# A change to a kernel

A Trainium2 kernel in raw Bass. Each change is traced through the code before it is run; then its result is given, and at the end why.

## The inputs

From the reference program:

~~~python
D_MODEL = 1024
BATCH = 1
SEQ = 1024
DEPTH = 2
GRID_W = 64
CTX_LEN = 256
HEAD_DIM = 64
ROPE_THETA = 10000.0
Q_BLOCK = 128
RMS_EPS = 1e-6
SUBLN_EPS = 1e-5
A_HEADS = D_MODEL // (2 * HEAD_DIM)
A_KV_HEADS = A_HEADS // 4
A_WIDTH = A_HEADS * HEAD_DIM
A_KV_WIDTH = A_KV_HEADS * HEAD_DIM
A_COLS = A_WIDTH + 2 * A_KV_WIDTH
B_HEADS = D_MODEL // (2 * HEAD_DIM)
B_WIDTH = B_HEADS * HEAD_DIM
RWKV_W_LORA = 64
RWKV_A_LORA = 64
RWKV_V_LORA = 32
RWKV_G_LORA = 128
RWKV_GN_EPS = 64e-5
DECAY_SCALE = math.exp(-0.5)
B_SPLITS = (B_WIDTH, 2 * B_WIDTH, 3 * B_WIDTH, 3 * B_WIDTH + RWKV_W_LORA,
            3 * B_WIDTH + RWKV_W_LORA + RWKV_A_LORA)
B_COLS = 3 * B_WIDTH + RWKV_W_LORA + RWKV_A_LORA + RWKV_G_LORA
EVEN_COLS = A_COLS + B_COLS
C_HEADS = D_MODEL // (2 * HEAD_DIM)
C_QK = C_HEADS * 2 * HEAD_DIM
ODD_COLS = 2 * C_QK + C_HEADS * 2 * HEAD_DIM
N_GROUPS = 4
EXPERTS_PER_GROUP = 8
N_EXPERTS = N_GROUPS * EXPERTS_PER_GROUP
TOP_K = 2
EXPERT_BLOCK = 128
~~~

The reference program's inputs, by name, type and shape:

~~~text
x: float32 [1, 1024, 1024]
c: float32 [1, 1024]
ctx: float32 [1, 256, 1024]
c_ctx: float32 [1024]
mod_w: float32 [2, 1024, 6144]
mod_b: float32 [2, 6144]
ev_w_in: float32 [1, 1024, 2560]
ev_w_out: float32 [1, 1024, 1024]
ev_q_gain: float32 [1, 64]
ev_k_gain: float32 [1, 64]
ev_mu_prev: float32 [1, 1792]
ev_mu_next: float32 [1, 1792]
ev_w0: float32 [1, 2, 512]
ev_w2: float32 [1, 2, 64, 512]
ev_a0: float32 [1, 2, 512]
ev_a2: float32 [1, 2, 64, 512]
ev_g2: float32 [1, 128, 512]
ev_k_k: float32 [1, 512]
ev_k_a: float32 [1, 512]
ev_r_k: float32 [1, 8, 64]
ev_gn_w: float32 [1, 512]
ev_gn_b: float32 [1, 512]
ev_v0: float32 [0, 512]
ev_v1: float32 [0, 512, 32]
ev_v2: float32 [0, 32, 512]
od_w_in: float32 [1, 1024, 3072]
od_w_out: float32 [1, 1024, 1024]
od_lq1: float32 [1, 64]
od_lk1: float32 [1, 64]
od_lq2: float32 [1, 64]
od_lk2: float32 [1, 64]
od_subln: float32 [1, 128]
moe_w_grp: float32 [2, 1024, 4]
moe_b_grp: float32 [2, 4]
moe_w_rt: float32 [2, 1024, 32]
moe_b_rt: float32 [2, 32]
moe_w_gate: float32 [2, 32, 1024, 512]
moe_w_up: float32 [2, 32, 1024, 512]
moe_w_down: float32 [2, 32, 512, 1024]
final_gain: float32 [1024]
~~~

## The kernel

This version passes the check below. Parts that the changes do not touch are left out, as marked.

~~~python
import math
from contextlib import ExitStack
import numpy as np
import concourse.bass as bass
from concourse import mybir
F32 = mybir.dt.float32
F32R = mybir.dt.float32r
U32 = mybir.dt.uint32
I32 = mybir.dt.int32
ALU = mybir.AluOpType
ACT = mybir.ActivationFunctionType
AX = mybir.AxisListType
ds = bass.ds
P = 128
D = 1024
KT = D // P
SEQ, CTX = 1024, 256
TOK = SEQ + CTX
NT = TOK // P
CT = CTX // P
HD = 64
# ... lines 22 to 24 left out
AH, AKV = 8, 2
AW, AKW = AH * HD, AKV * HD
A_COLS = AW + 2 * AKW
BH = 8
BW = BH * HD
# ... lines 30 to 32 left out
NG, EPG, NE = 4, 8, 32
EH = D // 2
MODS = 6 * D
# ... lines 36 to 40 left out
    def sb(self, name, shape, dt=F32):
        return self.ctx.enter_context(self.nc.sbuf_tensor(f"{self.tag}_{name}", shape, dt))
    def ps(self, name, shape=(P, 512), dt=F32):
        return self.ctx.enter_context(self.nc.psum_tensor(f"{self.tag}_{name}", list(shape), dt))
    def sem(self, name):
        self.mine.append(self.nc.alloc_semaphore(f"{self.tag}_{name}"))
        return self.mine[-1]
# ... lines 48 to 51 left out
    def __init__(self, sem, base=0):
        self.sem, self.base, self.n = sem, base, 0
    def did(self, ins, by=1):
        ins.then_inc(self.sem, by)
        self.n += by
        return self.base + self.n
def mods_phase(nc, sems, d, rows_):
    RING, NCH = 4, MODS // 512
# ... lines 60 to 64 left out
        rows = s.sb("rows", [34, 2, MODS])
        w = s.sb("w", [P, RING, KT, 512])
        acc = [s.ps(f"acc{u}") for u in range(RING // 2)]
        cond_in, bias_in, sil_done, out_done = s.sem("cond_in"), s.sem("bias_in"), s.sem("sil_done"), s.sem("out")
        w_in = [s.sem(f"w_in{u}") for u in range(RING)]
# ... lines 70 to 122 left out
def norm_phase(nc, sems, tag, d, layer, which, src, hT, ident_dram, rows_out=None, first=0):
# ... lines 124 to 126 left out
        ident = s.sb("ident", [P, P])
# ... lines 128 to 132 left out
        ss = s.sb("ss", [P, 2])
# ... lines 134 to 136 left out
        tr = [[s.ps(f"tr{u}{b}") for b in range(2)] for u in range(2)]
        const_in, eps_set, scale_done = s.sem("const_in"), s.sem("eps_set"), s.sem("scale_done")
        x_in = [s.sem(f"x_in{u}") for u in range(4)]
# ... lines 140 to 163 left out
                def body(j, n, par, cond):
                    for u in range(2):
                        sp.wait_ge(x_free, 2 * n + u + 1)
                        sp.dma_start(x[:, 2 * par + u, :], src[ds(j * (2 * P) + u * P, P), :]).then_inc(x_in[2 * par + u], 16)
# ... lines 168 to 237 left out
                def body(j, n, par, cond):
                    for u in range(2):
                        pe.wait_ge(h_done, 2 * n + u + 1)
                        for b in range(2):
                            pe.wait_ge(tr_free, 4 * n + 2 * u + b + 1)
                            for k in range(4):
                                kk = 4 * b + k
                                last = nc.tensor.transpose(tr[u][b][:, k * P:(k + 1) * P], h[:, u, kk * P:(kk + 1) * P], ident[:, :])
                            last.then_inc(tr_done, 1)
# ... lines 247 to 257 left out
        wh, wl = s.sb("wh", [P, 2, KT, 2 * P], F32R), s.sb("wl", [P, 2, KT, 2 * P], F32R)
        o = s.sb("o", [P, 2, TOK])
        acc = [[s.ps(f"acc{u}{c}") for c in range(3)] for u in range(2)]
        w_in = [s.sem(f"w_in{u}") for u in range(2)]
        o_out = [s.sem(f"o_out{u}") for u in range(2)]
# ... lines 263 to 277 left out
                def body(i, more):
                    for u in range(U):
                        if u % 2 == 0:
                            pe.wait_ge(rest_done, 2 + 2 * i + u // 2 + 1)
                        pe.wait_ge(dve_ev, 2 * (U * i + u) + 2)
                        pe.wait_ge(act_ev, U * i + u + 1)
                        at = slice((u % 2) * P, (u % 2 + 1) * P)
                        for c, (t0, n) in enumerate(TCH):
                            for k in range(KT):
                                for x, (a, b) in enumerate(((wh, lead), (wh, rest), (wl, lead))):
                                    mm = nc.tensor.matmul(acc[u % 2][c][:, 0:n], a[:, u // 2, k, at], b[:, k, t0:t0 + n],
                                                          start=k == 0 and x == 0, stop=k == KT - 1 and x == 2)
                            mm.then_inc(mm_done, 1)
# ... lines 291 to 298 left out
                def body(i, more):
                    for u in range(U):
                        dve.wait_ge(o_out[u % 2], 16 * (2 * i + u // 2 + 1))
                        for c in (0, 2):
                            t0, n = TCH[c]
                            dve.wait_ge(mm_done, 3 * (U * (i + 1) + u) + c + 1)
                            nc.vector.tensor_copy(o[:, u % 2, t0:t0 + n], acc[u % 2][c][:, 0:n]).then_inc(dve_ev, 1)
                        if u % 2 == 1 and more:
                            split(i + 1, u // 2)
# ... lines 308 to 319 left out
                def body(i, more):
                    for u in range(U):
                        act.wait_ge(o_out[u % 2], 16 * (2 * i + u // 2 + 1))
                        t0, n = TCH[1]
                        act.wait_ge(mm_done, 3 * (U * (i + 1) + u) + 2)
                        nc.scalar.activation(o[:, u % 2, t0:t0 + n], acc[u % 2][1][:, 0:n], ACT.Copy).then_inc(act_ev, 1)
                        act.wait_ge(act_ev, 2 + U * i + u + 1)
                        act.wait_ge(dve_ev, 4 + 2 * (U * i + u) + 2)
                        act.dma_start(outT[ds(i * (U * P) + u * P, P), :], o[:, u % 2, :]).then_inc(o_out[u % 2], 16)
                        if u % 2 == 1 and more:
                            split(i + 1, u // 2)
# ... lines 331 to 336 left out
def qk_phase(nc, sems, tag, d, projT, tiles, vrows, V, gains=None):
    with ExitStack() as ctx:
        s = Scope(nc, ctx, sems, tag)
        cos, sin = s.sb("cos", [P, SEQ]), s.sb("sin", [P, SEQ])
        ident, ones = s.sb("ident", [P, P]), s.sb("ones", [P, P])
# ... lines 342 to 350 left out
        acc = [[s.ps(f"acc{u}{c}") for c in range(3)] for u in range(2)]
        tr = [s.ps(f"tr{b}") for b in range(2)]
        const_in, eps_set = s.sem("const_in"), s.sem("eps_set")
        x_in = [s.sem(f"x_in{u}") for u in range(2)]
        v_in = [s.sem(f"v_in{u}") for u in range(2)]
        o_out = [s.sem(f"o_out{u}") for u in range(2)]
# ... lines 357 to 375 left out
        with nc.Block() as block:
# ... lines 377 to 391 left out
                def body(n, u, src, dst, g):
                    sp.wait_ge(xn_done, 2 * n + u + 1)
                    for h, rows in enumerate(src):
                        q = P // len(src)
                        sp.dma_start(x[h * q:(h + 1) * q, u, :], rows).then_inc(x_in[u], 16)
# ... lines 397 to 403 left out
            def _(act):
# ... lines 405 to 407 left out
                def body(n, u, src, dst, g):
                    if gains is not None:
                        act.wait_ge(x_in[u], x_seen(g, n))
                        act.wait_ge(ss_done, 6 * n + 3 * u + 3)
                        nc.scalar.activation(sq[:, u, :], x[:, u, :], ACT.Square).then_inc(sq_done, 1)
                        for c, (t0, w) in enumerate(TCH):
                            act.wait_ge(ss_done, 6 + 6 * n + 3 * u + c + 1)
                            act.wait_ge(o_done, 2 * n + u + 1)
                            nc.scalar.activation(sd[:, u, t0:t0 + w], acc[u][c][:, 0:w], ACT.Sqrt, scale=1.0, bias=eps[:, 0:1]).then_inc(sd_done, 1)
                def store(n, u, src, dst, g):
                    act.wait_ge(o_done, 2 + 2 * n + u + 1)
                    act.dma_start(dst, xn[:, u, :]).then_inc(o_out[u], 16)
# ... lines 420 to 435 left out
                    def body(n, u, src, dst, g):
                        pe.wait_ge(sq_done, 2 * n + u + 1)
                        pe.wait_ge(sd_done, 6 * n + 3 * u + 3)
                        for c, (t0, w) in enumerate(TCH):
                            nc.tensor.matmul(acc[u][c][:, 0:w], ones[:, :], sq[:, u, t0:t0 + w], start=True, stop=True).then_inc(ss_done, 1)
# ... lines 441 to 457 left out
                def body(n, u, src, dst, g):
                    dve.wait_ge(o_out[u], 16 * (n + 1))
                    if gains is not None:
                        dve.wait_ge(sd_done, 6 + 6 * n + 3 * u + 3)
                        nc.vector.reciprocal(sd[:, u, :], sd[:, u, :]).then_inc(rs_done, 1)
                        dve.wait_ge(rs_done, 2 * n + u + 1)
                        nc.vector.scalar_tensor_tensor(out=xn[:, u, :], in0=x[:, u, :], scalar=gain[:, g:g + 1], in1=sd[:, u, :], op0=ALU.mult, op1=ALU.mult).then_inc(xn_done, 1)
                    else:
                        dve.wait_ge(x_in[u], x_seen(g, n))
                        nc.vector.tensor_scalar(xn[:, u, :], x[:, u, :], HD ** -0.5 if g == 0 else 1.0, None, ALU.mult).then_inc(xn_done, 1)
                    dve.wait_ge(xn_done, 2 + 2 * n + u + 1)
                    nc.vector.tensor_tensor(ra[:, u, :], xn[:, u, CTX:TOK], cos[:, :], ALU.mult).then_inc(ra_done, 1)
                    nc.vector.stream_shuffle(sh[:, u, :], xn[:, u, CTX:TOK], SWAP16).then_inc(sh_done, 1)
# ... lines 471 to 478 left out
                def body(n, u, src, dst, g):
                    pool.wait_ge(sh_done, 2 * n + u + 1)
                    nc.gpsimd.tensor_tensor(sh[:, u, :], sh[:, u, :], sin[:, :], ALU.mult).then_inc(rb_done, 1)
# ... lines 482 to 490 left out
def attn_phase(nc, sems, tag, d, qT, kmap, K, V, out, pairs, q0, nq, nk, diff):
    LAG = 2 if diff else 1
    RING = 2 * LAG
# ... lines 494 to 504 left out
    with ExitStack() as ctx:
        s = Scope(nc, ctx, sems, tag)
        ident = s.sb("ident", [P, P])
# ... lines 508 to 516 left out
        tr, acc = s.ps("tr"), s.ps("acc")
        const_in, q_zero, lam_step, lam_done, lam_exp = (s.sem(n) for n in ("const_in", "q_zero", "lam_step", "lam_done", "lam_exp"))
        q_in = [s.sem(f"q_in{u}") for u in range(2)]
        o_out = [s.sem(f"o_out{u}") for u in range(2)]
# ... lines 521 to 535 left out
        with nc.Block() as block:
# ... lines 537 to 601 left out
            def _(dve):
                if diff:
                    dve.wait_ge(const_in, 16 * 5)
                    st = Steps(lam_step)
                    for i in range(2):
                        dve.wait_ge(lam_step, st.did(nc.vector.tensor_tensor(lqk[:, 2 * i, :], lqk[:, 2 * i, :], lqk[:, 2 * i + 1, :], ALU.mult)))
                        at = st.did(nc.vector.reduce_sum(lam[:, i:i + 1], lqk[:, 2 * i, :], AX.X))
# ... lines 609 to 617 left out
                def combine(n, t):
# ... lines 619 to 621 left out
                    at = st.did(nc.vector.reciprocal(recip[:, u, :], total[:, u, :]))
                    dve.wait_ge(small, at)
                    at = st.did(nc.vector.scalar_tensor_tensor(out=mix[:, u:u + 1], in0=total[:, u, 0:1], scalar=lam[:, 6:7],
# ... lines 625 to 690 left out
GAP = TOK + 1
# ... lines 692 to 697 left out
        self.sem, self.names, self.n = sem, names, 0
    def did(self, name, ins):
        assert self.names[self.n] == name, (self.names[self.n], name)
        self.n += 1
        ins.then_inc(self.sem, 1)
    def wait(self, eng, name):
        eng.wait_ge(self.sem, self.names.index(name) + 1)
# ... lines 705 to 713 left out
    plan.did(tag, nc.vector.scalar_tensor_tensor(out=o, in0=x[:, 2:2 + GAP], scalar=mu[:, 1:2], in1=o, op0=ALU.mult, op1=ALU.add))
# ... lines 715 to 720 left out
def rwkv_shared_phase(nc, sems, d, projT, lora, gate):
    with ExitStack() as ctx:
# ... lines 723 to 726 left out
        zeroed, x_in, mu_in, out_done = (s.sem(n) for n in ("zeroed", "x_in", "mu_in", "out_done"))
        dv = Plan(s.sem("dve"), [f"{t}{i}" for t in ("lora", "gate") for i in SHIFT_STEPS])
# ... lines 729 to 754 left out
def rwkv_prep_phase(nc, sems, j, d, projT, lora, kr, bk, last, vflip, vtok, srk):
    with ExitStack() as ctx:
# ... lines 757 to 762 left out
        ones, ident = s.sb("ones", [P, P]), s.sb("ident", [P, P])
        ind = s.sb("ind", [P, 2])
        wl = s.sb("wl", [P, 4, P])
        restart = s.sb("restart", [P, 2, GAP])
        kk, nrm = s.sb("kk", [P, GAP]), s.sb("nrm", [P, GAP])
# ... lines 768 to 772 left out
        zeroed, x_in, c_in, v_out = (s.sem(n) for n in ("zeroed", "x_in", "c_in", "v_out"))
        K_K, K_A, R_K, W0, A0, ONE_KA = 0, 1, 2, 3, 5, 7
        parts = [(dr, which) for which in range(2) for dr in DIRS]
        dv = Plan(s.sem("dve"), [f"{t}{i}" for t in "vkr" for i in SHIFT_STEPS] + ["one_ka", "cum0", "df0", "cum1", "df1", "nmax", "rn", "kk"]
                  + [f"{n}{dr}" for dr in DIRS for n in ("f", "kd", "be", "kap", "rho", "last", "bet", "key")] + ["ksum", "rk0", "rk"])
        ac = Plan(s.sem("act"), ["vt0", "vt1", "vt2", "sq"] + [f"{'za'[w]}{dr}{c}" for dr, w in parts for c in range(3)]
                  + ["n0", "n1", "n2"] + [f"{n}{dr}" for dr in DIRS for n in ("pex", "pin", "inv")] + ["srk"])
        pp = Plan(s.sem("pe"), ["vt0", "vt1", "vt2", "n0", "n1", "n2"] + [f"{'za'[w]}{dr}{c}" for dr, w in parts for c in range(3)] + ["srk"])
# ... lines 781 to 921 left out
class Rounds:
    def __init__(self, sem, names):
        self.sem, self.names, self.n = sem, names, 0
    def did(self, name, ins):
        assert self.names[self.n % len(self.names)] == name, (self.names[self.n % len(self.names)], name)
        self.n += 1
        ins.then_inc(self.sem, 1)
    def wait(self, eng, name, m):
        eng.wait_ge(self.sem, len(self.names) * m + self.names.index(name) + 1)
LEVELS = range(1, 6)
def rwkv_scan_phase(nc, sems, j, d, kr, bk, last, vflip, yout):
    ROUNDS = NCK // 2
    CR = CTXCK // 2
    with ExitStack() as ctx:
        s = Scope(nc, ctx, sems, f"rs{j}")
        ident, levels = s.sb("ident", [P, P]), s.sb("levels", [P, 6, P])
        tri, first = s.sb("tri", [P, 2, 2, 2, P]), s.sb("first", [P, 2, 2, P])
# ... lines 939 to 944 left out
        X, Y, Z = (s.sb(n, [P, 2, 2, P]) for n in "XYZ")
# ... lines 946 to 951 left out
        c_in, zeroed, y_sum, y_out = (s.sem(n) for n in ("c_in", "zeroed", "y_sum", "y_out"))
# ... lines 953 to 961 left out
        ak = Rounds(s.sem("act_kr"), [f"kr{g}" for g in GS])
        pb = Rounds(s.sem("pe_seq"), [f"{n}{c}{dr}" for c in GS for n in "RUyd" for dr in DIRS])
        ab = Rounds(s.sem("act_seq"), [f"{n}{c}{dr}" for c in GS for n in "RUy" for dr in DIRS])
        vb = Rounds(s.sem("dve_seq"), [f"S{c}{dr}" for c in GS for dr in DIRS])
        gb = Rounds(s.sem("pool_seq"), [f"Sl{c}{dr}" for c in GS for dr in DIRS])
# ... lines 967 to 971 left out
        def rounds(eng, body):
# ... lines 973 to 981 left out
        with nc.Block() as block:
# ... lines 983 to 1032 left out
            def _(pe):
# ... lines 1034 to 1138 left out
                def products(m, par):
                    for g in GS:
                        gk.wait(pe, f"bk{g}", m)
                        ak.wait(pe, f"kr{g}", m)
                        if not (isinstance(m, int) and m == 0):
                            va.wait(pe, f"Z5{g}", m - 1)
                        for dr in DIRS:
                            x = nc.tensor.matmul(bankZ[g][:, dr * 256:(dr + 1) * 256], BK[:, g, dr, :, :].rearrange("p a t -> p (a t)"), KR[:, par, g, dr, :, :], start=True, stop=True)
                        pg.did(f"G{g}", x)
# ... lines 1148 to 1150 left out
            def _(act):
# ... lines 1152 to 1164 left out
                def body(m, par, inv, seq, ctx_inv, ctx_seq):
# ... lines 1166 to 1179 left out
                    def turned():
                        if not (isinstance(m, int) and m < 2):
                            pb.wait(act, "d11", m - 2)
                        for g in GS:
                            pa.wait(act, f"T{g}", m)
                            T = bankY[g][:, 0:256].rearrange("p (d t) -> p d t", d=2)
# ... lines 1186 to 1220 left out
            def _(dve):
                dve.wait_ge(c_in, 64)
                dve.wait_ge(zeroed, 2)
                def body(m, par, inv, seq, ctx_inv, ctx_seq):
# ... lines 1225 to 1245 left out
                    def take_product(l, g):
                        pa.wait(dve, f"L{l}a{g}", m)
                        at = bankY[g][:, 256:512] if l == 1 else bankZ[g][:, 0:256]
                        va.did(f"Z{l}{g}", nc.vector.tensor_copy(Z[:, g, :, :], at.rearrange("p (d t) -> p d t", d=2)))
                    def correct(l, g):
                        pa.wait(dve, f"L{l}b{g}", m)
                        corr = bankY[g][:, 256:512].rearrange("p (d t) -> p d t", d=2)
                        if l == 5:
                            va.did(f"X5{g}", nc.vector.tensor_tensor(Yf[:, par, g, :, :], Y[:, g, :, :], corr, ALU.subtract))
                        else:
                            va.did(f"X{l}{g}", nc.vector.tensor_tensor(X[:, g, :, :], X[:, g, :, :], corr, ALU.subtract))
# ... lines 1257 to 1284 left out
                rounds(dve, body)
# ... lines 1286 to 1289 left out
def pair_loop(eng, first, body):
    if first < CT:
        body(0, 0, 1)
    else:
        body(first // 2, 0, 0)
    with eng.Fori(first // 2 + 1, NT // 2) as i:
        body(i, i - first // 2, 0)
def is0(m):
    return isinstance(m, int) and m == 0
def readout_phase(nc, sems, d, y, gate, vtok, srk, out):
    with ExitStack() as ctx:
        s = Scope(nc, ctx, sems, "ro")
        g2, gnw, gnb = (s.sb(n, [P, BW]) for n in ("g2", "gnw", "gnb"))
        eps = s.sb("eps", [P, 1])
        x, sq, t, bonus, o = (s.sb(n, [P, 2, BW]) for n in ("x", "sq", "t", "bonus", "o"))
        gs = s.sb("gs", [P, 2, P])
        mean, var, sd, rs = (s.sb(n, [P, 2, BH]) for n in ("mean", "var", "sd", "rs"))
        acc = [s.ps(f"acc{u}") for u in range(2)]
        c_in, eps_set = s.sem("c_in"), s.sem("eps_set")
        x_in, o_out = [s.sem(f"x_in{u}") for u in range(2)], [s.sem(f"o_out{u}") for u in range(2)]
        US = range(2)
        dv = Rounds(s.sem("dve"), [f"{n}{u}" for n in ("sum", "mean", "cen", "var", "rs", "nrm", "out") for u in US])
        ac = Rounds(s.sem("act"), [f"{n}{u}" for n in ("sq", "sd") for u in US])
        po = Rounds(s.sem("pool"), [f"gs{u}" for u in US] + [f"bonus{u}" for u in US] + [f"{n}{u}" for n in ("w", "b", "sum") for u in US])
        pp = Rounds(s.sem("pe"), [f"g{u}" for u in US])
        heads = lambda z: z.rearrange("p (h c) -> p h c", c=HD)
        spread = lambda z: z.rearrange("p (h o) -> p h o", o=1).to_broadcast([P, BH, HD])
        rounds = NT // 2
        with nc.Block() as block:
            @block.sync
            def _(sp):
# ... lines 1321 to 1332 stand in the diff
                def body(i, m, cond):
                    c0 = i * (2 * P) + (0 if cond else 1)
                    for u in US:
                        if not is0(m):
                            pp.wait(pool, f"g{u}", m - 1)
                        po.did(f"gs{u}", nc.gpsimd.tensor_copy(gs[:, u, :], gate[:, ds(c0 + u * P, P)]))
                    for u in US:
                        if not is0(m):
                            po.wait(pool, f"sum{u}", m - 1)
                        po.did(f"bonus{u}", nc.gpsimd.tensor_tensor(heads(bonus[:, u, :]), vtok[:, ds(i * 2 + u, 1), :].rearrange("p o (h c) -> p (o h) c", c=HD),
                                                                    srk[:, ds(i * 2 + u, 1), :].rearrange("p o h -> p h o").to_broadcast([P, BH, HD]), ALU.mult))
                    for u in US:
                        dv.wait(pool, f"nrm{u}", m)
                        po.did(f"w{u}", nc.gpsimd.tensor_tensor(t[:, u, :], t[:, u, :], gnw[:, :], ALU.mult))
                    for u in US:
                        po.wait(pool, f"w{u}", m)
                        po.wait(pool, f"bonus{u}", m)
                        po.did(f"b{u}", nc.gpsimd.tensor_tensor(bonus[:, u, :], bonus[:, u, :], gnb[:, :], ALU.add))
                    for u in US:
                        po.wait(pool, f"b{u}", m)
                        po.did(f"sum{u}", nc.gpsimd.tensor_tensor(t[:, u, :], t[:, u, :], bonus[:, u, :], ALU.add))
                pair_loop(pool, 0, body)
            @block.tensor
            def _(pe):
                pe.wait_ge(c_in, 48)
                def body(i, m, _c):
                    for u in US:
                        po.wait(pe, f"gs{u}", m)
                        if not is0(m):
                            dv.wait(pe, f"out{u}", m - 1)
                        pp.did(f"g{u}", nc.tensor.matmul(acc[u][:, :], gs[:, u, :], g2[:, :], start=True, stop=True))
# ... lines 1364 to 1371 stand in the diff
                        dv.wait(act, f"cen{u}", m)
                        ac.did(f"sq{u}", nc.scalar.activation(sq[:, u, :], t[:, u, :], ACT.Square))
# ... lines 1374 to 1385 stand in the diff
                def body(i, m, _c):
                    for u in US:
                        dve.wait_ge(x_in[u], 16 * m + 16)
                        dv.did(f"sum{u}", nc.vector.reduce_sum(mean[:, u, :], heads(x[:, u, :]), AX.X))
                    for u in US:
                        dv.wait(dve, f"sum{u}", m)
                        dv.did(f"mean{u}", nc.vector.tensor_scalar(mean[:, u, :], mean[:, u, :], 1.0 / HD, None, ALU.mult))
                    for u in US:
                        dv.wait(dve, f"mean{u}", m)
                        dv.did(f"cen{u}", nc.vector.tensor_tensor(heads(t[:, u, :]), heads(x[:, u, :]), spread(mean[:, u, :]), ALU.subtract))
                    for u in US:
                        ac.wait(dve, f"sq{u}", m)
                        dv.did(f"var{u}", nc.vector.reduce_sum(var[:, u, :], heads(sq[:, u, :]), AX.X))
                    for u in US:
                        ac.wait(dve, f"sd{u}", m)
                        dv.did(f"rs{u}", nc.vector.reciprocal(rs[:, u, :], sd[:, u, :]))
                    for u in US:
                        dv.wait(dve, f"rs{u}", m)
                        dv.did(f"nrm{u}", nc.vector.tensor_tensor(heads(t[:, u, :]), heads(t[:, u, :]), spread(rs[:, u, :]), ALU.mult))
                    for u in US:
                        pp.wait(dve, f"g{u}", m)
                        po.wait(dve, f"sum{u}", m)
                        dve.wait_ge(o_out[u], 16 * m + 16)
                        dv.did(f"out{u}", nc.vector.tensor_tensor(o[:, u, :], t[:, u, :], acc[u][:, :], ALU.mult))
                pair_loop(dve, 0, body)
def outproj_phase(nc, sems, tag, d, layer, o_dram, w_dram, src, dst, first=0, subln=None):
    LAMBDA_INIT = 0.8 - 0.6 * math.exp(-0.3)
    US = range(2)
# ... lines 1414 to 1435 stand in the diff
        rounds = (NT - first) // 2
        with nc.Block() as block:
            @block.sync
            def _(sp):
                sp.dma_start(ident[:, :], d["ident"]).then_inc(c_in, 16)
                for c in range(2):
# ... lines 1442 to 1460 stand in the diff
                    pool.wait_ge(c_in, 16 * nc_in)
                    def body(i, m, _c):
                        for u in US:
                            dv.wait(pool, f"nrm{u}", m)
                            po.did(f"sub{u}", nc.gpsimd.tensor_tensor(heads(o[:, u, :]), heads(o[:, u, :]),
                                                                      sub[:, :].rearrange("p (o n) -> p o n", o=1).to_broadcast([P, CH, P]), ALU.mult))
                    pair_loop(pool, first, body)
# ... lines 1468 to 1497 stand in the diff
                    if pre:
# ... lines 1499 to 1521 stand in the diff
                if pre:
# ... lines 1523 to 1528 stand in the diff
                            ac.wait(dve, f"sq{u}", m)
                            dv.did(f"ss{u}", nc.vector.reduce_sum(ss[:, u, :], heads(t[:, u, :]), AX.X))
                        for u in US:
                            ac.wait(dve, f"sd{u}", m)
                            dv.did(f"rs{u}", nc.vector.reciprocal(rs[:, u, :], sd[:, u, :]))
# ... lines 1534 to 1539 stand in the diff
                            dv.did(f"g{b}{u}", nc.vector.tensor_tensor(t[:, u, b * 512:(b + 1) * 512], acc[u][b][:, :], gate[:, cond, b * 512:(b + 1) * 512], ALU.mult))
                        dve.wait_ge(x_in[u], 16 * m + 16)
                        for b in US:
                            dv.wait(dve, f"g{b}{u}", m)
                            dv.did(f"x{b}{u}", nc.vector.tensor_tensor(x[:, u, b * 512:(b + 1) * 512], t[:, u, b * 512:(b + 1) * 512], x[:, u, b * 512:(b + 1) * 512], ALU.add))
                pair_loop(dve, first, body)
BR = 64
NPM = (2 * TOK + NE * (BR - 1)) // BR // 2 + 1
NPT = NPM + 1
NBT = 2 * NPT
WR = 3
CAP = TOK // BR
T_NP, T_EXP, T_PEND, T_CODE = 0, 1, 1 + NE, 1 + 2 * NE
T_COLS = T_CODE + NPT
class Chain:
    def __init__(self, eng, sem):
        self.eng, self.sem, self.n = eng, sem, 0
    def did(self, ins):
        ins.then_inc(self.sem, 1)
        self.n += 1
        self.eng.wait_ge(self.sem, self.n)
def route_phase(nc, sems, tag, d, layer, hT, first, slot_dram, slots, gates, tok, table):
    T = NT - first
    TD = NG + NE
    with ExitStack() as ctx:
        s = Scope(nc, ctx, sems, tag)
        wr = s.sb("wr", [P, KT, TD])
        bias = s.sb("bias", [P, TD])
        ident, ones, before, iota = (s.sb(n, [P, P]) for n in ("ident", "ones", "before", "iota"))
        desc = s.sb("desc", [P, EPG])
        tokid = s.sb("tokid", [P, NT])
# ... lines 1571 to 1579 left out
        oh = s.sb("oh", [P, 2, T, EPG])
        OH = s.sb("OH", [P, 2, T, NE])
        A = s.sb("A", [P, T, NE])
# ... lines 1583 to 1590 left out
        acc = [s.ps(f"acc{c}") for c in range(3)]
        bankL, bankR, bankT = s.ps("bankL"), s.ps("bankR"), s.ps("bankT")
        c_in, w_in, lg_done, lt_done, l_done, tr_done, exp_in, exp_done = (s.sem(n) for n in (
            "c_in", "w_in", "lg_done", "lt_done", "l_done", "tr_done", "exp_in", "exp_done"))
# ... lines 1595 to 1598 left out
        with nc.Block() as block:
            @block.sync
            def _(sp):
                wv = lambda w: w.rearrange("(k p) n -> p k n", p=P)
                sp.dma_start(wr[:, :, 0:NG], wv(d["moe_w_grp"][layer])).then_inc(w_in, 16)
                sp.dma_start(wr[:, :, NG:TD], wv(d["moe_w_rt"][layer])).then_inc(w_in, 16)
                sp.dma_start(ident[:, :], d["ident"]).then_inc(c_in, 16)
# ... lines 1606 to 1628 left out
            def _(pe):
                pe.wait_ge(w_in, 32)
# ... lines 1631 to 1640 left out
                rows = A[:, :, :].rearrange("p t e -> p (t e)")
                nc.tensor.matmul(bankR[:, 0:T * NE], before[:, :], rows, start=True, stop=True).then_inc(rank_done, 1)
                nc.tensor.matmul(acc[0][:, 0:T * NE], ones[:, :], rows, start=True, stop=True).then_inc(rank_done, 1)
                pe.wait_ge(back_in, 16)
                nc.tensor.transpose(bankT[:, 0:NPT], back[:, :], ident[0:NPT, 0:NPT]).then_inc(back_t, 1)
            @block.scalar
            def _(act):
                for c, (t0, n) in enumerate(chunks):
                    act.wait_ge(lg_done, c + 1)
                    nc.scalar.activation(lgT[:, c * 512:c * 512 + n], acc[c][0:TD, 0:n], ACT.Copy).then_inc(lt_done, 1)
# ... lines 1651 to 1655 left out
            def _(dve):
# ... lines 1657 to 1672 left out
                dve.sem_inc(exp_in, 1)
# ... lines 1674 to 1683 left out
                dve.sem_inc(exp_in, 1)
# ... lines 1685 to 1694 left out
                dve.sem_inc(a_done, 1)
# ... lines 1696 to 1727 left out
                dve.sem_inc(slots_done, 1)
# ... lines 1729 to 1751 left out
def experts_phase(nc, sems, tag, d, layer, rows, yb, tok, table, fill):
    WCOLS = 2 * KT * EH + (EH // P) * D
    UP, DOWN = KT * EH, 2 * KT * EH
    HT = EH // P
    with ExitStack() as ctx:
        s = Scope(nc, ctx, sems, tag)
        ident = s.sb("ident", [P, P])
# ... lines 1759 to 1765 left out
        tr = [s.ps(f"tr{b}") for b in range(2)]
        bG, bU, bA = s.ps("bG"), s.ps("bU"), s.ps("bA")
        bY = [s.ps(f"bY{b}") for b in range(2)]
        c_in, idx_done, x_in, xtr, xT_done = (s.sem(n) for n in (
            "c_in", "idx_done", "x_in", "xtr", "xT_done"))
        w_in = [[s.sem(f"w_in{part}{u}") for u in range(WR)] for part in ("gate", "up", "down")]
# ... lines 1772 to 1779 left out
        with nc.Block() as block:
            @block.sync
            def _(sp):
                sp.dma_start(ident[:, :], d["ident"]).then_inc(c_in, 16)
                def fetch(u, e, tiles, part):
                    if tiles is not None:
                        sp.wait_ge((g_done, u_done, y_done)[part], (1, 1, 2)[part] * tiles)
                    name, at, kk, n = (("moe_w_gate", 0, KT, EH), ("moe_w_up", UP, KT, EH), ("moe_w_down", DOWN, HT, D))[part]
                    sp.dma_start(w[:, u * WCOLS + at:u * WCOLS + at + kk * n].rearrange("p (o k n) -> p o k n", o=1, n=n),
                                 wv(name)[:, ds(e, 1), :, :]).then_inc(w_in[part][u], 16)
                def arrived(u, times, part):
                    sp.wait_ge(w_in[part][u], 16 * times)
                    sp.sem_inc(w_ready[part], 1)
# ... lines 1793 to 1814 left out
                if fill:
                    with sp.Fori(0, n) as i:
                        sp.sem_inc(filled, 16)
                    sp.wait_ge(filled, 16 * NPT)
                    sp.sem_inc(ended, 1)
            @block.gpsimd
            def _(pool):
# ... lines 1822 to 1825 left out
                nc.gpsimd.indirect_dma_start(x[:, :], None, rows[:, :], bass.IndirectOffsetOnAxis(idx[:, 0:1], 0)).then_inc(x_in, 16)
                with pool.Fori(0, n) as i:
                    pool.wait_ge(x_in, 16 * i + 16)
# ... lines 1829 to 1831 left out
                    pool.sem_inc(go, 1)
                    nc.gpsimd.indirect_dma_start(x[:, :], None, rows[:, :], bass.IndirectOffsetOnAxis(idx[:, 0:1], 0)).then_inc(x_in, 16)
            @block.tensor
            def _(pe):
                pe.wait_ge(c_in, 16)
                n = load(pe, slice(T_NP, T_NP + 1), NPM)
                def turn(i, again):
                    pe.wait_ge(x_in, 16 * i + 16)
                    for b in range(2):
                        if again:
                            pe.wait_ge(xT_done, 2 * i - 1 + b)
                        for k in range(4):
                            t = nc.tensor.transpose(tr[b][:, k * P:(k + 1) * P], x[:, (4 * b + k) * P:(4 * b + k + 1) * P], ident[:, :])
                        t.then_inc(xtr, 1)
                turn(0, False)
                with pe.Fori(0, n) as i:
# ... lines 1848 to 1850 left out
                    def products(bank, stationary, tiles, offset, n, done):
                        for u in range(WR):
                            with pe.If(slot1 == u):
                                for k in range(tiles):
                                    nc.tensor.matmul(bank[0:BR, :], stationary[:, k, 0:BR], w[:, ds(slot0 + (offset + k * n), 512)],
                                                     start=k == 0, stop=k == tiles - 1)
                                    at = u * WCOLS + offset + k * n
                                    m = nc.tensor.matmul(bank[BR:P, :], stationary[:, k, BR:P], w[:, at:at + 512], start=k == 0, stop=k == tiles - 1)
                                m.then_inc(done, 1)
# ... lines 1860 to 1876 left out
            def _(act):
                n = load(act, slice(T_NP, T_NP + 1), NPM)
                act.sem_inc(ye_act, 1)
                act.sem_inc(y_out, 16)
                def turned(i):
                    for b in range(2):
                        act.wait_ge(xtr, 2 * i + b + 1)
                        nc.scalar.activation(xT[:, 4 * b:4 * b + 4, :], tr[b][:, :].rearrange("p (k t) -> p k t", k=4), ACT.Copy).then_inc(xT_done, 1)
                turned(0)
                with act.Fori(0, n) as i:
# ... lines 1887 to 1892 left out
                    nc.scalar.activation(y[:, 0:512], bY[0][:, :], ACT.Copy).then_inc(ye_act, 1)
# ... lines 1894 to 1897 left out
                act.sem_inc(ended, 1)
# ... lines 1899 to 1912 left out
def combine_phase(nc, sems, tag, d, layer, yb, src, dst, slots, gates, first=0, final_gain=None):
    US = range(2)
    fin = final_gain is not None
    with ExitStack() as ctx:
# ... lines 1917 to 1922 left out
        ss, sd, rs = (s.sb(n, [P, 2]) for n in ("ss", "sd", "rs"))
        gt = s.sb("gt", [P, 2, 2])
        c_in, eps_set = s.sem("c_in"), s.sem("eps_set")
        y_in, x_in, x_out = ([s.sem(f"{n}{u}") for u in US] for n in ("y_in", "x_in", "x_out"))
        po = Rounds(s.sem("pool"), [f"idx{u}" for u in US])
        dv = Rounds(s.sem("dve"), [f"{n}{u}" for u in US for n in ("g", "a", "b")] + [f"mod{u}" for u in US] + [f"x{u}" for u in US] + ([f"{n}{u}" for n in ("rs", "out") for u in US] if fin else []))
        ac = Rounds(s.sem("act"), [f"{n}{u}" for n in ("ss", "sd") for u in US])
        go = s.sem("go")
        last_name = "out" if fin else "x"
        rounds = (NT - first) // 2
# ... lines 1933 to 1939 left out
                def body(i, m, _c):
                    for u in US:
                        if not is0(m):
                            sp.wait_ge(x_out[u], 16 * m)
                        sp.dma_start(x[:, u, :], src[ds(i * (2 * P) + u * P, P), :]).then_inc(x_in[u], 16)
# ... lines 1945 to 1948 left out
                def body(i, m, cond):
                    for u in US:
                        if not is0(m):
                            pool.wait_ge(y_in[u], 32 * m)
                        po.did(f"idx{u}", nc.gpsimd.tensor_copy(idx[:, u, :, :], slots[:, :, ds(i * 2 + (u - first), 1)]))
                    for u in US:
                        po.wait(pool, f"idx{u}", m)
                        if not is0(m):
                            dv.wait(pool, f"b{u}", m - 1)
                        pool.sem_inc(go, 1)
                        for k in range(2):
                            nc.gpsimd.indirect_dma_start(yr[:, u, k, :], None, yb[:, :], bass.IndirectOffsetOnAxis(idx[:, u, k, :], 0)).then_inc(y_in[u], 16)
# ... lines 1961 to 2010 left out
def build(nc, d, out):
# ... lines 2012 to 2016 left out
    x0, x1, x2, x3 = (dram(f"x{i}_dram", (TOK, D)) for i in range(4))
# ... lines 2018 to 2031 left out
    def moe(layer, src_rows, dst, first, gain):
        with ExitStack() as ctx:
            T = NT - first
# ... lines 2035 to 2038 left out
                norm_phase(nc, sems, f"nb{layer}", d, layer, SHIFT2, src_rows, hT, d["ident"], rows_out=h, first=first)
# ... lines 2040 to 2053 left out
        attn_phase(nc, sems, "ac", d, qT, kv_of, K, V, o, AH // 2, 0, CT, CT, False)
# ... lines 2055 to 2083 left out
def shape_constants():
# ... lines 2085 to 2090 left out
    at = (c // 32) * nf + c % nf
# ... lines 2092 to 2141 left out
~~~

## The check

Each version is built for the chip and then run in the instruction-level simulator with its race detector on. The run must end, and the outputs must be finite and agree with the reference within bounds. A version can fail by a data race, a semaphore race, a deadlock, NaN or inf, wrong values, a read of memory that it has not written, or a refusal by the build. The simulator fills memory that was never written with NaN and refuses most reads of bytes that still belong to an earlier tile.

## Change 1, to the kernel above

~~~diff
--- before.py
+++ after.py
@@ -1321,12 +1321,23 @@
                 sp.dma_start(g2[:, :], d["ev_g2"][0]).then_inc(c_in, 16)
                 sp.dma_start(gnw[:, :], row_of(d["ev_gn_w"][0])).then_inc(c_in, 16)
                 sp.dma_start(gnb[:, :], row_of(d["ev_gn_b"][0])).then_inc(c_in, 16)
+                for u in US:
+                    sp.sem_inc(o_out[u], 16)
+                def store(i, m):
+                    for u in US:
+                        dv.wait(sp, f"out{u}", m)
+                        sp.dma_start(out[ds(i * (2 * P) + u * P, P), AW:AW + BW], o[:, u, :]).then_inc(o_out[u], 16)
                 def body(i, m, _c):
                     for u in US:
                         if not is0(m):
                             dv.wait(sp, f"cen{u}", m - 1)
                         sp.dma_start(x[:, u, :], y[ds(i * (2 * P) + u * P, P), :]).then_inc(x_in[u], 16)
+                    if not is0(m):
+                        store(i - 1, m - 1)
                 pair_loop(sp, 0, body)
+                store(rounds - 1, rounds - 1)
+                for u in US:
+                    sp.wait_ge(o_out[u], 16 * (rounds + 1))
             @block.gpsimd
             def _(pool):
                 pool.wait_ge(c_in, 48)
@@ -1364,8 +1375,6 @@
                 pair_loop(pe, 0, body)
             @block.scalar
             def _(act):
-                for u in US:
-                    act.sem_inc(o_out[u], 16)
                 act.wait_ge(eps_set, 1)
                 def body(i, m, _c):
                     for u in US:
@@ -1374,12 +1383,7 @@
                     for u in US:
                         dv.wait(act, f"var{u}", m)
                         ac.did(f"sd{u}", nc.scalar.activation(sd[:, u, :], var[:, u, :], ACT.Sqrt, scale=1.0 / HD, bias=eps[:, 0:1]))
-                    for u in US:
-                        dv.wait(act, f"out{u}", m)
-                        act.dma_start(out[ds(i * (2 * P) + u * P, P), AW:AW + BW], o[:, u, :]).then_inc(o_out[u], 16)
                 pair_loop(act, 0, body)
-                for u in US:
-                    act.wait_ge(o_out[u], 16 * (rounds + 1))
             @block.vector
             def _(dve):
                 nc.vector.memset(eps[:, :], GN_EPS).then_inc(eps_set, 1)
@@ -1414,22 +1418,26 @@
     with ExitStack() as ctx:
         s = Scope(nc, ctx, sems, tag)
         ident = s.sb("ident", [P, P])
-        w = s.sb("w", [P, KT, D])
+        w = s.sb("w", [P, 2, D])
+        wh, wl = s.sb("wh", [P, KT, D], F32R), s.sb("wl", [P, KT, D], F32R)
         gate = s.sb("gate", [P, 2, D])
         o, x, t = (s.sb(n, [P, 2, D]) for n in ("o", "x", "t"))
-        oT = s.sb("oT", [P, 2, KT, P])
+        oh, ol = s.sb("oh", [P, 2, KT, P], F32R), s.sb("ol", [P, 2, KT, P], F32R)
         tr = [[s.ps(f"tr{u}{b}") for b in range(2)] for u in US]
         acc = [[s.ps(f"acc{u}{b}") for b in range(2)] for u in US]
-        c_in, w_in, eps_set = s.sem("c_in"), s.sem("w_in"), s.sem("eps_set")
+        c_in, w_in, eps_set = s.sem("c_in"), [s.sem("w_in0"), s.sem("w_in1")], s.sem("eps_set")
+        w_lead, w_rest = s.sem("w_lead"), s.sem("w_rest")
         o_in, x_in, x_out = ([s.sem(f"{n}{u}") for u in US] for n in ("o_in", "x_in", "x_out"))
         pre = subln is not None
         if pre:
             sub, eps = s.sb("sub", [P, P]), s.sb("eps", [P, 1])
             ss, sd, rs = (s.sb(n, [P, 2, CH]) for n in ("ss", "sd", "rs"))
-        dv = Rounds(s.sem("dve"), ([f"{n}{u}" for n in ("ss", "rs", "nrm") for u in US] if pre else []) + [f"{n}{b}{u}" for u in US for n in ("g", "x") for b in US])
+        dv = Rounds(s.sem("dve"), ([f"{n}{u}" for n in ("ss", "rs", "nrm") for u in US] if pre else []) + [f"lo{b}{u}" for u in US for b in US]
+                    + [f"{n}{b}{u}" for u in US for n in ("g", "x") for b in US])
         ac = Rounds(s.sem("act"), ([f"{n}{u}" for n in ("sq", "sd") for u in US] if pre else []) + [f"T{b}{u}" for u in US for b in US])
         po = Rounds(s.sem("pool"), [f"sub{u}" for u in US])
-        pp = Rounds(s.sem("pe"), [f"T{b}{u}" for u in US for b in US] + [f"o{b}{u}" for u in US for b in US])
+        pt = Rounds(s.sem("pe_T"), [f"T{b}{u}" for u in US for b in US])
+        pp = Rounds(s.sem("pe"), [f"o{b}{u}" for u in US for b in US])
         heads = lambda z: z.rearrange("p (h c) -> p h c", c=P)
         spread = lambda z: z.rearrange("p (h o) -> p h o", o=1).to_broadcast([P, CH, P])
         nc_in = 3 + (1 if pre else 0)
@@ -1442,19 +1450,30 @@
                     sp.dma_start(gate[:, c, :], row_of(d["mods"][layer, c, GATE1 * D:(GATE1 + 1) * D])).then_inc(c_in, 16)
                 if pre:
                     sp.dma_start(sub[:, :], row_of(subln)).then_inc(c_in, 16)
+                def store(i, m):
+                    for u in US:
+                        dv.wait(sp, f"x1{u}", m)
+                        sp.dma_start(dst[ds(i * (2 * P) + u * P, P), :], x[:, u, :]).then_inc(x_out[u], 16)
                 def body(i, m, _c):
                     for u in US:
-                        rows = ds(i * (2 * P) + u * P, P)
                         if not is0(m):
-                            pp.wait(sp, f"T1{u}", m - 1)
-                        sp.dma_start(o[:, u, :], o_dram[rows, :]).then_inc(o_in[u], 16)
+                            pt.wait(sp, f"T1{u}", m - 1)
+                        sp.dma_start(o[:, u, :], o_dram[ds(i * (2 * P) + u * P, P), :]).then_inc(o_in[u], 16)
+                    if not is0(m):
+                        store(i - 1, m - 1)
+                    for u in US:
                         if not is0(m):
                             sp.wait_ge(x_out[u], 16 * m)
-                        sp.dma_start(x[:, u, :], src[rows, :]).then_inc(x_in[u], 16)
+                        sp.dma_start(x[:, u, :], src[ds(i * (2 * P) + u * P, P), :]).then_inc(x_in[u], 16)
                     if is0(m):
                         for k in range(KT):
-                            sp.dma_start(w[:, k, :], w_dram[k * P:(k + 1) * P, :]).then_inc(w_in, 16)
+                            if k >= 2:
+                                sp.wait_ge(w_rest, k - 1)
+                            sp.dma_start(w[:, k % 2, :], w_dram[k * P:(k + 1) * P, :]).then_inc(w_in[k % 2], 16)
                 pair_loop(sp, first, body)
+                store(NT // 2 - 1, rounds - 1)
+                for u in US:
+                    sp.wait_ge(x_out[u], 16 * rounds)
             if pre:
                 @block.gpsimd
                 def _(pool):
@@ -1468,30 +1487,48 @@
             @block.tensor
             def _(pe):
                 pe.wait_ge(c_in, 16 * nc_in)
-                pe.wait_ge(w_in, 16 * KT)
-                def body(i, m, _c):
-                    for u in US:
-                        if pre:
-                            po.wait(pe, f"sub{u}", m)
-                        else:
-                            pe.wait_ge(o_in[u], 16 * m + 16)
-                        for b in US:
-                            if not is0(m):
-                                ac.wait(pe, f"T{b}{u}", m - 1)
-                            for k in range(4):
-                                x_ = nc.tensor.transpose(tr[u][b][:, k * P:(k + 1) * P], o[:, u, (4 * b + k) * P:(4 * b + k + 1) * P], ident[:, :])
-                            pp.did(f"T{b}{u}", x_)
-                    for u in US:
-                        ac.wait(pe, f"T1{u}", m)
-                        for b in US:
-                            if not is0(m):
-                                dv.wait(pe, f"g{b}{u}", m - 1)
-                            for k in range(KT):
-                                x_ = nc.tensor.matmul(acc[u][b][:, :], oT[:, u, k, :], w[:, k, b * 512:(b + 1) * 512], start=k == 0, stop=k == KT - 1)
-                            pp.did(f"o{b}{u}", x_)
-                pair_loop(pe, first, body)
+                def turn(m, u):
+                    if pre:
+                        po.wait(pe, f"sub{u}", m)
+                    else:
+                        pe.wait_ge(o_in[u], 16 * m + 16)
+                    for b in US:
+                        if not is0(m):
+                            dv.wait(pe, f"lo{b}{u}", m - 1)
+                        for k in range(4):
+                            x_ = nc.tensor.transpose(tr[u][b][:, k * P:(k + 1) * P], o[:, u, (4 * b + k) * P:(4 * b + k + 1) * P], ident[:, :])
+                        pt.did(f"T{b}{u}", x_)
+                def products(m, u):
+                    if is0(m) and u == 0:
+                        pe.wait_ge(w_rest, KT)
+                    dv.wait(pe, f"lo1{u}", m)
+                    for b in US:
+                        if not is0(m):
+                            dv.wait(pe, f"g{b}{u}", m - 1)
+                        for k in range(KT):
+                            for n, (p, q) in enumerate(((oh, wh), (oh, wl), (ol, wh))):
+                                x_ = nc.tensor.matmul(acc[u][b][:, :], p[:, u, k, :], q[:, k, b * 512:(b + 1) * 512], start=k == 0 and n == 0, stop=k == KT - 1 and n == 2)
+                        pp.did(f"o{b}{u}", x_)
+                def body(m):
+                    for u in US:
+                        products(m, u)
+                        if not pre:
+                            turn(m + 1, u)
+                    if pre:
+                        for u in US:
+                            turn(m + 1, u)
+                for u in US:
+                    turn(0, u)
+                body(0)
+                with pe.Fori(1, rounds - 1) as m:
+                    body(m)
+                for u in US:
+                    products(rounds - 1, u)
             @block.scalar
             def _(act):
+                for k in range(KT):
+                    act.wait_ge(w_in[k % 2], 16 * (k // 2 + 1))
+                    nc.scalar.activation(wh[:, k, :], w[:, k % 2, :], ACT.Copy).then_inc(w_lead, 1)
                 if pre:
                     act.wait_ge(eps_set, 1)
                 def body(i, m, _c):
@@ -1499,23 +1536,18 @@
                         for u in US:
                             act.wait_ge(o_in[u], 16 * m + 16)
                             if not is0(m):
-                                act.wait_ge(x_out[u], 16 * m)
+                                dv.wait(act, f"x1{u}", m - 1)
                             ac.did(f"sq{u}", nc.scalar.activation(t[:, u, :], o[:, u, :], ACT.Square))
                         for u in US:
                             dv.wait(act, f"ss{u}", m)
                             ac.did(f"sd{u}", nc.scalar.activation(sd[:, u, :], ss[:, u, :], ACT.Sqrt, scale=1.0 / P, bias=eps[:, 0:1]))
                     for u in US:
                         for b in US:
-                            pp.wait(act, f"T{b}{u}", m)
+                            pt.wait(act, f"T{b}{u}", m)
                             if not is0(m):
                                 pp.wait(act, f"o1{u}", m - 1)
-                            ac.did(f"T{b}{u}", nc.scalar.activation(oT[:, u, 4 * b:4 * b + 4, :], tr[u][b][:, :].rearrange("p (k t) -> p k t", k=4), ACT.Copy))
-                    for u in US:
-                        dv.wait(act, f"x1{u}", m)
-                        act.dma_start(dst[ds(i * (2 * P) + u * P, P), :], x[:, u, :]).then_inc(x_out[u], 16)
+                            ac.did(f"T{b}{u}", nc.scalar.activation(oh[:, u, 4 * b:4 * b + 4, :], tr[u][b][:, :].rearrange("p (k t) -> p k t", k=4), ACT.Copy))
                 pair_loop(act, first, body)
-                for u in US:
-                    act.wait_ge(x_out[u], 16 * rounds)
             @block.vector
             def _(dve):
                 dve.wait_ge(c_in, 16 * nc_in)
@@ -1523,6 +1555,9 @@
                     nc.vector.memset(eps[:, :], SUBLN_EPS).then_inc(eps_set, 1)
                     nc.vector.tensor_scalar(sub[:, :], sub[:, :], 1.0 - LAMBDA_INIT, None, ALU.mult).then_inc(eps_set, 1)
                     dve.wait_ge(eps_set, 2)
+                for k in range(KT):
+                    dve.wait_ge(w_lead, k + 1)
+                    nc.vector.tensor_tensor(wl[:, k, :], w[:, k % 2, :], wh[:, k, :].bitcast(F32), ALU.subtract).then_inc(w_rest, 1)
                 def body(i, m, cond):
                     if pre:
                         for u in US:
@@ -1534,6 +1569,11 @@
                         for u in US:
                             dv.wait(dve, f"rs{u}", m)
                             dv.did(f"nrm{u}", nc.vector.tensor_tensor(heads(o[:, u, :]), heads(o[:, u, :]), spread(rs[:, u, :]), ALU.mult))
+                    for u in US:
+                        for b in US:
+                            ac.wait(dve, f"T{b}{u}", m)
+                            at = (slice(None), u, slice(4 * b, 4 * b + 4), slice(None))
+                            dv.did(f"lo{b}{u}", nc.vector.tensor_tensor(ol[at], tr[u][b][:, :].rearrange("p (k t) -> p k t", k=4), oh[at].bitcast(F32), ALU.subtract))
                     for u in US:
                         for b in US:
                             pp.wait(dve, f"o{b}{u}", m)
~~~

### Trace

1. Hunks, in order.
   - Readout sync: gains the `o_out` seed, `store` with a one-round lag, a last store and the drain.
   - Readout scalar: loses the seed, the stores and the drain.
   - Outproj allocations: `w` shrinks to two slots. `wh`, `wl`, `oh`, `ol` arrive in F32R and `oT` goes. `w_in` becomes two semaphores, `w_lead`, `w_rest` and `pt` are new, and `dv` gains `lo{b}{u}`.
   - Outproj sync: lagged stores, a weight ring paced by `w_rest`, and the drain.
   - Outproj tensor: split into `turn` and `products`, software pipelined, three matmuls per k.
   - Outproj scalar: converts weights to `wh`, writes `oh`, no longer stores; the `sq` wait changes.
   - Outproj vector: writes `wl` and `ol`.

2. Readout stores. Does the lag starve vector? Vector waits `o_out[u], 16 * m + 16` before `out{u}`.
   - m=0 needs 16, given by `sp.sem_inc(o_out[u], 16)`.
   - m=1 needs 32, which is the seed plus store 0. Sync issues store 0 in trip 1, after x loads that need only `cen{u}` of round 0. Store 0 needs `out{u}` of round 0.
   - m=4 needs 80, the seed plus stores 0 to 3; store 3 is in trip 4.
   - `store(rounds - 1, rounds - 1)` is store 4, and the drain is 16*6 = 96. Rows are i-1 with round m-1, and i equals m here.

   No cycle arises, and each `o` overwrite follows its store's full count.

3. Readout scalar without its `out{u}` wait. Can `sq` be overwritten early? In round m-1 scalar waits `var{u}` for both u before `sd`, and `var` is the reader of `sq`. The `cen{u}` wait of round m is also a count on the one `dv` semaphore above everything of round m-1. Writing `sd` in round m follows `var{u}` of round m, whose count includes `rs` of m-1. Both closed by those counts.

4. Allocations. Per partition: `w` 8 KiB, `wh`+`wl` 64, `gate` 8, `o,x,t` 24, `oh`+`ol` 16, identity 0.5, plus about 0.5 of `sub` and small tiles. That is about 121 KiB against about 208 usable, so this phase fits; whatever else is live at the call is left out. PSUM: `tr` 4 banks plus `acc` 4 banks is 8 of 8, as before.

5. Weight ring. Slot k%2 is refilled for k>=2 after `sp.wait_ge(w_rest, k - 1)`.
   - k=2 needs 1, so subtraction 0 is finished, and it follows copy 0 through `w_lead`.
   - k=7 needs 6, so subtraction 5 on slot 1 is finished.
   - Scalar waits `16 * (k // 2 + 1)`: k=0 at 16 on `w_in0`, k=6 at 64 on it.

   Can two DMAs on one `w_in` mix counts, as the Trainium skill's DMA page warns? The next DMA on that semaphore is issued only after the former's data was consumed, so no. Sync blocks here on vector; vector needs `c_in` (issued earlier), its own `eps_set`, and `w_lead`. Scalar starts the copies first and needs only `w_in`. No cycle.

6. F32R operands. `wh` and `oh` are written by ACT.Copy into F32R, `wl` and `ol` by a vector subtract into F32R. The passing projection already multiplies F32R `wh`/`wl` stationaries, with starts and stops over three terms. Here both operands of every matmul are F32R, the stationary is 128 columns, the output is 512 fp32 in one bank. The `ol` subtract reads `tr` from PSUM and `oh` from SBUF; the skill's PSUM page permits one PSUM tensor input on VectorE. `start=k == 0 and n == 0` opens one group per bank, and `stop` is on k=7, n=2. Numerically hi·hi + hi·lo + lo·hi omits only lo·lo.

7. Counter orders. `pt` names run T00, T10, T01, T11; `turn(m,0)` then `turn(m,1)` makes that order whether or not `products` sits between. `pp` names run o00, o10, o01, o11 and `products` matches. `dv` lists lo00, lo10, lo01, lo11 after `nrm`, and the new vector loop is u outer, b inner. Each loop body traces one complete round, so the asserts hold.

8. Tensor pipeline with pre false, rounds 5. `turn(0,0)`, `turn(0,1)`, then `body(0)`: `products(0,0)` waits `w_rest` 8 and `lo10` of round 0, which needs scalar T and `pt` of round 0, both available. `turn(1,0)` has an int m of 1, so it waits `lo00`, `lo10` of round 0 and `o_in` 32.
   - Sync in trip 1 issues the o loads first, after `pt` T1u of round 0, before any store wait. So `turn(1,0)` ahead of `products(0,1)` does not hang.
   - Middle: `turn(3,0)` in `body(2)` needs the o load of trip 3, which sits behind store 1 and x loads of trip 2. Store 1 needs x11 of round 1, thus `products(1,1)`, already issued in `body(1)`. No dependence on `products(2,1)`.
   - Loop trips are m=1..3, with `turn` up to 4; then `products(4,u)`. Turns total 5 and products total 5.

9. Pre true: would `turn(m+1)` wait on vector work that needs `products(m)`? `sub{u}` of m+1 needs `nrm{u}` of m+1, which follows all g and x of round m on vector. The code places both turns after both products, so those products are already issued. Scalar `sq` of m+1 waits `x1{u}` of m, also served by them. The o loads of m+1 need only `pt` of m. Closed.

10. PSUM and operand reuse.
   - `tr[u][b]`: scalar reads it, vector reads it after `ac.wait(dve, f"T{b}{u}", m)`, and the next transpose waits `lo{b}{u}`. No two engines share the bank at once.
   - `oh`: scalar rewrites after `o1{u}` of m-1; the vector read of it is covered because those products waited `lo1{u}`.
   - `ol`: vector rewrites in round m+1 after its own g waits through `o11` of round m.
   - `acc[u][b]`: rewritten after `g{b}{u}` of m-1.

11. `t` and `x`. With the scalar store gone, `sq` of round m waits `x1{u}` of m-1, the last reader of that half of `t`. For non-pre, g of m+1 waits `o{b}{u}` of m+1, whose products waited `lo1{u}` of m+1, a `dv` count above every x of round m. `x` is reloaded after `sp.wait_ge(x_out[u], 16 * m)`: trip 1 asks 16 and store 0 was just issued; trip 4 asks 64. The drain is 16*rounds. With first=2, `pair_loop` gives i=1,m=0 through i=4,m=3; `store(i - 1, m - 1)` then `store(4, 3)` covers rows 1 to 4.

12. Weights before first use: the tensor wait `w_rest, KT` happens at round 0, u=0 only, enough because nothing rewrites `wh` or `wl`. `ident` is covered by `c_in`. Every new tile has a writer ahead of its reader.

13. Weighing: no unordered access, unmet wait or illegal operand emerged. The riskiest new access is the vector read of `tr` beside scalar and tensor use, closed by the `T{b}{u}` wait and by `turn` waiting on `lo{b}{u}`. Residual doubt lies in space held by the unseen caller and builder rules for F32R. The forecast is a pass.

Verdict before the run: it passes the check (chance of passing: 89 in 100).

### Result

The version passed the check.

## Why change 1 passed

A near version deadlocked:

~~~text
DeadlockException: Deadlock detected!
simulate(): machine quiescent with 9 timeline(s) still parked — deadlock:
  Core 0: DVE waits for PE, PE waits for PL, PL waits for DVE.
  The program has branches, so an instruction said to be still to come may never run.
  Core 0: DVE is stuck at I-27244 (TensorTensor, kernel.py:1576): o1_pe (Sem116) is 2 and must be >= 3. PE I-26793 (Matmult, kernel.py:1510) would add 1, but comes 32 instructions after I-26759, where PE is stuck; 9 more instructions would add to it.
[cut]
~~~

From that version to this one:

~~~diff
--- before.py
+++ after.py
@@ -1513,5 +1513,9 @@
                     for u in US:
                         products(m, u)
-                        turn(m + 1, u)
+                        if not pre:
+                            turn(m + 1, u)
+                    if pre:
+                        for u in US:
+                            turn(m + 1, u)
                 for u in US:
                     turn(0, u)
~~~

The easiest place to break is the tensor queue when `pre` is true. There `turn(m + 1, u)` waits `po.wait(pe, f"sub{u}", m)` for the next round. Pool's `sub{u}` waits `nrm{u}` of that round. Vector reaches it only after the current round's `g` and `x` for both u, and these need `products(m, 1)`.

The near version ran `turn(m + 1, u)` straight after each `products(m, u)`. PE therefore parked before `products(0, 1)`. The message shows `o1_pe` at 2: `o00` and `o10` were done, and DVE wanted the third count, `o01`. I-26793 would have added it, but it lay behind the stuck I-26759. The printed ring, DVE on PE, PE on PL, PL on DVE, fits `g01` of round 0, `sub0` of round 1 and `nrm0` of round 1; the message prints no names for the last two.

`if pre:` with both turns after both products removes the cycle. Without `pre`, `turn` waits `o_in`, which sync fills without needing `products(m, 1)`, so interleaving is safe. The rule comes from the code: on one in-order queue, an instruction must not wait for work that needs a later instruction of that queue.

On a chip. No chip run of this version is shown, and a pass in the simulator leaves that open.

The trace in hindsight. The forecast was right. Step 9 decided it: it asked whether the early turn waits on vector work that needs the current products, and closed it by the placement of both turns after both products. Its words "The `o` loads of m+1 need only `pt` of m" are false: on the sync queue those loads also come after trip m's `store(i - 1, m - 1)` and the `x` loads behind `x_out` at 16*m, and after trip 0's weight waits. None of these needs `products(m, 1)`, so the conclusion stands.

The recounts hold: `o_out` 80 at m=4, drain 96, `w_in0` 64 at k=6, 121 KiB, rows 1 to 4 with first=2. Five rounds in step 8 assumes first=0; the call is left out. The pass settles the doubts about caller space and F32R in the build and simulator only.

To carry over. When a change software-pipelines an in-order engine queue by issuing the next round's work early, follow each early wait through the other engines, and check that it needs nothing issued later on that same queue. Do this for each variant, such as `pre` true and false, since the producer behind the wait can differ.
